# A change to a kernel

A Trainium2 kernel in Tile. Each change is traced through the code before it is run; then its result is given, and at the end why.

## The inputs

From the reference program:

~~~python
D_MODEL = 1024
BATCH = 1
SEQ = 256
DEPTH = 2
MLA_HEADS = 6
MLA_Q_RANK = 384
MLA_KV_RANK = 256
MLA_NOPE = 64
MLA_ROPE = 32
MLA_QK = MLA_NOPE + MLA_ROPE
MLA_V = 64
DIFF_HEADS = 4
DIFF_QK = 64
DIFF_V = 2 * DIFF_QK
GQA_HEADS = 6
GQA_KV_HEADS = 2
GQA_GROUP = GQA_HEADS // GQA_KV_HEADS
GQA_DIM = 64
GRID_W = 64
Q_BLOCK = 128
ROPE_THETA = 10000.0
EPS = 1e-6
FFN_HIDDEN = -(-(8 * D_MODEL) // (3 * 256)) * 256
IN_SIZES = [
    MLA_Q_RANK, MLA_KV_RANK, MLA_ROPE,
    DIFF_HEADS * 2 * DIFF_QK, DIFF_HEADS * 2 * DIFF_QK, DIFF_HEADS * DIFF_V,
    GQA_HEADS * GQA_DIM, GQA_KV_HEADS * GQA_DIM, GQA_KV_HEADS * GQA_DIM,
]
IN_WIDTH = sum(IN_SIZES)
IN_OFFSETS = [int(v) for v in np.cumsum(IN_SIZES)[:-1]]
MIX_WIDTH = MLA_HEADS * MLA_V + DIFF_HEADS * DIFF_V + GQA_HEADS * GQA_DIM
HEAD_DIM = 64
NA_HEADS = 8
NA_WIDTH = NA_HEADS * HEAD_DIM
NA_KH_MAX = 8
NA_KW = 16
NA_QCOLS = 16
NA_KCOLS = NA_QCOLS + NA_KW
SW_HEADS = 8
SW_KV_HEADS = 2
SW_WINDOW = 128
def setup_inputs(seed=0):
    out = dict(first_inputs(seed))
    for name, value in second_inputs(seed + 1).items():
        if name != "x":
            out[name + "_2"] = value
    return out
def setup_inputs(seed=0):
    import zlib
    import numpy as np
    out = dict(_drawn_inputs(seed))
    spreads = {}
    factors = {'mla_q_norm': 8.0,
     'mla_kv_norm': 8.0,
     'mla_q_gain': 8.0,
     'mla_k_gain': 8.0,
     'diff_q_gain': 4.109,
     'diff_k_gain': 3.832,
     'diff_out_gain': 4.325,
     'gqa_q_gain': 8.0,
     'gqa_k_gain': 8.0,
     'ffn_norm': 3.022,
     'emb_ln_g_2': 7.748,
     'emb_ln_b_2': 7.743,
     'b_gate_2': 34.288,
     'na_rpb_2': 8.0,
     'sw_sink_2': 64.0}
    for name, (base, spread) in spreads.items():
        noise = np.random.default_rng([zlib.crc32(name.encode()), seed]).standard_normal(out[name].shape)
        drawn = base * np.exp(spread * noise) if base else spread * noise
        out[name] = __import__('jax').numpy.asarray(drawn.astype(out[name].dtype))
    for name, factor in factors.items():
        out[name] = (out[name] * factor).astype(out[name].dtype)
    return out
~~~

## The kernel

This version passes the check below. Parts that the changes do not touch are left out, as marked.

~~~python
import math
from contextlib import ExitStack
import numpy as np
import concourse.bacc as bacc
import concourse.bass as bass
import concourse.tile as tile
from concourse import mybir
from concourse.bass_utils import run_bass_kernel_spmd
F32 = mybir.dt.float32
F32R = mybir.dt.float32r
I32 = mybir.dt.int32
AF = mybir.ActivationFunctionType
OP = mybir.AluOpType
AX = mybir.AxisListType.X
PSUM = bass.MemoryType.PSUM
D = 1024
L = 2
FF = 2816
FFE = 3584
NE = 8
EPS = 1e-6
LN_EPS = 1e-5
ALPHA = (2 * L) ** 0.25
NEG = -1e30
SLOTS = 128
# ... lines 26 to 47 left out
TABS = _o
CST_W = dict(ident=128, ltri=128, ones=128, iota=128, tie=64)
CST_O = {}
# ... lines 51 to 56 left out
UAHEAD = 9
W1 = (1.0, 0.75, 0.8, 1.0)
W2 = (1.12, 1.12)
class Feed:
    def __init__(self, nc, wsp, rings):
        self.nc, self.wsp, self.rings = nc, wsp, rings
        self.units, self.pieces = [], []
        self.raws, self.tiles = {}, {}
        self.nu = self.np = 0
    def plan(self, W, nk, c0, n, cap=1024, ring="r1", off=0):
# ... lines 67 to 70 left out
        for u in range(0, nk, kk):
            kn = min(kk, nk - u)
            self.units.append((W[u * 128:(u + kn) * 128, c0:c0 + n], kn, n, ring))
            for s in range(0, kn, sk):
                m = min(sk, kn - s)
                self.pieces.append((len(self.units) - 1, s, m, n))
                out.append((len(self.pieces) - 1, off + u + s, m))
        return out
    def load(self, upto):
        while self.nu < min(upto, len(self.units)):
            ap, kn, n, ring = self.units[self.nu]
            if ring not in self.rings:
                return
            raw = self.rings[ring].tile([128, kn, n], F32, name="raw", tag="raw")
            self.nc.sync.dma_start(raw, ap.rearrange("(k p) n -> p k n", p=128))
            self.raws[self.nu] = raw
            self.nu += 1
    def split(self, upto):
        while self.np < min(upto, len(self.pieces)):
            u, s, m, n = self.pieces[self.np]
            self.load(u + UAHEAD)
            if u not in self.raws:
                return
            raw = self.raws[u]
            hi = self.wsp.tile([128, m, n], F32R, name="whi", tag="whi")
            lo = self.wsp.tile([128, m, n], F32R, name="wlo", tag="wlo")
            self.nc.scalar.activation(hi, raw[:, s:s + m], AF.Copy)
            self.nc.vector.tensor_sub(lo, raw[:, s:s + m], hi.bitcast(F32))
# ... lines 99 to 103 left out
def drain(g):
    for _ in g:
        pass
class Fill:
    def __init__(self, gen):
        self.gen, self.spent, self.due, self.done, self.held = gen, 0.0, 0.0, set(), False
    def step(self):
# ... lines 111 to 115 left out
        if isinstance(c, str):
            self.done.add(c)
# ... lines 118 to 124 left out
        self.held = False
        self.due = max(self.due, self.spent)
    def drive(self, main, each):
        for _ in main:
# ... lines 129 to 131 left out
def build(tc, T, out, stop=None):
    with ExitStack() as ctx:
        _build(ctx, tc, T, out, stop)
def _build(ctx, tc, T, out, stop):
    nc = tc.nc
    V, S, P, G = nc.vector, nc.scalar, nc.tensor, nc.gpsimd
    cst = ctx.enter_context(tc.tile_pool(name="cst", bufs=1))
    ring = ctx.enter_context(tc.tile_pool(name="ring", bufs=5))
    wsp = ctx.enter_context(tc.tile_pool(name="wsp", bufs=5))
    sm = ctx.enter_context(tc.tile_pool(name="sm", bufs=4))
    rings = {"r1": ring}
    feed = Feed(nc, wsp, rings)
    X = cst.tile([128, 2, D], F32, name="X")
    xs = T["x"].rearrange("(t p) d -> p t d", p=128)
    nc.sync.dma_start(X[:, 0], xs[:, 0])
    cc = cst.tile([128, CSTS], F32, name="cc")
    S.dma_start(cc, T["cst"])
    nc.sync.dma_start(X[:, 1], xs[:, 1])
    C = {k: cc[:, CST_O[k]:CST_O[k] + w] for k, w in CST_W.items()}
    ident = C["ident"]
    cols = cst.tile([128, L, COLS], F32, name="cols")
    G.dma_start(cols, T["cols"])
    def col(l, k, i=0):
        o = COL_O[k] + i
        return cols[:, l, o:o + 1]
    def brow(dst, name, off, n):
        src = T[name]
        G.dma_start(dst, bass.AP(tensor=src.tensor, offset=src.offset + off, ap=[[0, 128], [1, n]]))
    rows = {}
    def row(l, k):
        return rows[l][:, ROW_O[k]:ROW_O[k] + ROW_W[k]]
    mhalf = cst.tile([128, 32], F32, name="mhalf")
    V.memset(mhalf, -0.5)
    def rsq(src, mul, add, name):
        shp = list(src.shape)
        n = int(np.prod(shp[1:]))
        t = sm.tile(shp, F32, name=name + "v", tag="rsqv")
        V.tensor_scalar(t, src, mul, add, op0=OP.mult, op1=OP.add)
        r = sm.tile(shp, F32, name=name, tag="rsqr")
        mh = mhalf[:, :n]
        if len(shp) == 3:
            mh = mh.rearrange("p (a b) -> p a b", a=shp[1])
        G.tensor_tensor(r, t, mh, op=OP.pow)
        return r
    def bc(ap, n):
        return ap[:, :, None].to_broadcast(list(ap.shape) + [n])
    def bc4(r, n):
        return r[:, :, :, None].to_broadcast(list(r.shape) + [n])
    def split_t(ps, hi, lo, g=None):
        if g is not None:
            S.activation(hi, ps, AF.Copy, scale=g)
            V.scalar_tensor_tensor(lo, ps, g, hi.bitcast(F32), op0=OP.mult, op1=OP.subtract)
        else:
# ... lines 185 to 196 stand in the diff
            return (act.tile([128, m, 256], F32R, name="th", tag="th", bufs=3),
                    act.tile([128, m, 256], F32R, name="tl", tag="tl", bufs=3))
        def xb_t(src, m, th, tl, t, g=None):
            ps = pp.tile([128, m, 128], F32, name="tps", tag="pp")
            for k in range(m):
                P.transpose(ps[:, k], src[:, k * 128:k * 128 + 128], ident)
            ts = slice(t * 128, t * 128 + 128)
            split_t(ps, th[:, :, ts], tl[:, :, ts], g)
        def xb(src, m, g=None):
            th, tl = tpair(m)
            for t in range(2):
                xb_t(src[:, t], m, th, tl, t, g)
            return th, tl
        def xgain(src, m, gain):
            th, tl = tpair(m)
            for k in range(m):
                ps = pp.tile([128, 256], F32, name="tps", tag="pp")
                for t in range(2):
                    P.transpose(ps[:, t * 128:t * 128 + 128], src[:, t, k * 128:k * 128 + 128], ident)
                split_t(ps, th[:, k], tl[:, k], gain(k))
            return th, tl
        def mm3(ps, xt, k, t, hi, lo, first, last):
            xh, xl = xt
            ts = slice(t * 128, t * 128 + 128)
            P.matmul(ps, xh[:, k, ts], hi, start=first, stop=False)
            P.matmul(ps, xh[:, k, ts], lo, start=False, stop=False)
            P.matmul(ps, xl[:, k, ts], hi, start=False, stop=last)
        def lin(xt, plan, n, evac, mid=None, at=8):
            nk = plan[-1][1] + plan[-1][2]
            cost = 6 * n / 2400
            ps = [pp.tile([128, n], F32, name="mmp", tag="pp") for _ in range(2)]
            if mid is None:
                for i, k0, m in plan:
                    hi, lo = feed.get(i)
                    for j in range(m):
                        k = k0 + j
                        for t in range(2):
                            mm3(ps[t], xt[k // 4], k % 4, t, hi[:, j], lo[:, j], k == 0, k == nk - 1)
# ... lines 235 to 238 left out
            for t in range(2):
                for i, k0, m in plan:
                    hi, lo = feed.get(i, plan[0][0] + 5)
                    for j in range(m):
# ... lines 243 to 245 left out
                        mm3(ps[t], xt()[k // 4], k % 4, t, hi[:, j], lo[:, j], k == 0, k == nk - 1)
# ... lines 247 to 250 left out
        def lin_t(xbs, plans, evac, mid=None, at=4, after=None, before=None):
            ps = [[pp.tile([128, 512], F32, name="mmp", tag="pp") for _ in range(2)] for _ in range(2)]
            nb = len(plans)
            def mm(i, xt, t, k, hi, lo, m):
                for j in range(2):
                    js = slice(j * 512, j * 512 + 512)
                    mm3(ps[j][t], xt, k, t, hi[:, 0, js], lo[:, 0, js], i == 0 and k == 0, i == nb - 1 and k == m - 1)
            nxt = xbs[0]()
            for i, plan in enumerate(plans):
                cur = nxt
                m = len(plan)
                if i < nb - 1 and not (i == 0 and mid):
                    for q, (p, k, _) in enumerate(plan):
                        hi, lo = feed.get(p)
# ... lines 265 to 270 left out
                for t in range(2):
                    for q, (p, k, _) in enumerate(plan):
                        hi, lo = feed.get(p, plan[0][0] + 5)
# ... lines 274 to 289 left out
        def headsq(src, nh, d, name):
            o = sm.tile([128, 2, nh], F32, name=name, tag="hssq")
            m = nh if nh * d <= 512 else nh // 2
            for h in range(0, nh, m):
                j = hd.tile([128, 2, m, d], F32, name="hsq", tag="big")
                S.activation(j, src[:, :, h:h + m], AF.Square)
                V.tensor_reduce(o[:, :, h:h + m], j, axis=AX, op=OP.add)
            return o
        class Norm:
            def __init__(self, i, gname=None, goff=0):
                self.i = i
                self.g = tok([128, D], "ng")
                self.r, self.xg, self.st = [None, None], [None, None], [None, None]
                if i is None:
                    brow(self.g, gname, goff, D)
                else:
                    self.b = tok([128, D], "nb_")
                    brow(self.g, "lnrows", i * 2 * D, D)
                    brow(self.b, "lnrows", (i * 2 + 1) * D, D)
            def part(self, t, j):
                js = slice(j * 512, j * 512 + 512)
                if self.i is None:
                    if j == 0:
                        self.xg[t] = tok([128, D], "xg")
                        self.st[t] = sm.tile([128, 2], F32, name="xss", tag="xss")
                    V.tensor_mul(self.xg[t][:, js], X[:, t, js], self.g[:, js])
                    junk = hd.tile([128, 512], F32, name="junk", tag="big")
                    S.activation(junk, X[:, t, js], AF.Square, accum_out=self.st[t][:, j:j + 1])
                else:
                    if j == 0:
                        self.st[t] = sm.tile([128, 2, 6], F32, name="st", bufs=2)
                    V.bn_stats(self.st[t][:, j], X[:, t, js])
            def norm(self, t):
                if self.i is None:
                    o = sm.tile([128, 1], F32, name="xs1", tag="xs1")
                    V.tensor_add(o, self.st[t][:, 0:1], self.st[t][:, 1:2])
                    self.r[t] = rsq(o, 1.0 / D, EPS, "rx")
                    return
                mv = sm.tile([128, 2], F32, name="mv", bufs=2)
                V.bn_aggr(mv, self.st[t])
                r = rsq(mv[:, 1:2], 1.0, LN_EPS, "lnr")
                for j in range(2):
                    js = slice(j * 512, j * 512 + 512)
                    V.scalar_tensor_tensor(X[:, t, js], X[:, t, js], mv[:, 0:1], self.g[:, js],
                                           op0=OP.subtract, op1=OP.mult)
                for j in range(2):
                    js = slice(j * 512, j * 512 + 512)
                    V.scalar_tensor_tensor(X[:, t, js], X[:, t, js], r, self.b[:, js], op0=OP.mult, op1=OP.add)
            def xpose(self, t):
                if t == 0:
                    self.xt = [tpair(4), tpair(4)]
                src = X[:, t] if self.i is not None else self.xg[t]
                for b in range(2):
                    xb_t(src[:, b * 512:b * 512 + 512], 4, *self.xt[b], t)
            def resid(self, j, t, ps):
                js = slice(j * 512, j * 512 + 512)
                V.tensor_add(X[:, t, js], ps, X[:, t, js])
                self.part(t, j)
            def resid2(self, j, t, ps):
                js = slice(j * 512, j * 512 + 512)
                V.scalar_tensor_tensor(X[:, t, js], X[:, t, js], ALPHA, ps, op0=OP.mult, op1=OP.add)
                self.part(t, j)
        def qkT(q, k=None, kcol=None):
            ps = pp.tile([128, 2, 256], F32, name="qtp", tag="pp")
            srcs = [q] if k is None else [q, k]
            n, w = len(srcs), q(0).shape[-1]
# ... lines 356 to 366 left out
        def scores(q, qi, k, ki, rows_):
            sp = pp.tile([128, 2, 256], F32, name="sps", tag="pp")
            for t in range(2):
                ts = slice(t * 128, t * 128 + 128)
# ... lines 371 to 374 left out
        def softmax_e(sp, sc):
            mx = sm.tile([128, 2], F32, name="mx")
# ... lines 377 to 380 left out
            den = sm.tile([128, 2], F32, name="den")
# ... lines 382 to 387 left out
        def softmax_b(sp, bias, sink=None):
            e = hd.tile([128, 2, 258], F32, name="E2", tag="E", bufs=4)
            mx = sm.tile([128, 2], F32, name="mx")
# ... lines 391 to 398 left out
            den = sm.tile([128, 2], F32, name="den")
# ... lines 400 to 456 left out
        def rope(dst, src, tbl, nh, ng, f, pair=False):
# ... lines 458 to 515 left out
        PM = plan_moe(feed, T)
        def ffn(N, plan, M, evac, rstd):
            h = [tok([128, 2, n], "h") for _, n in FC]
            up, down = plan
            def hb(k0, m):
                th, tl = tpair(m)
                for t in range(2):
# ... lines 523 to 526 left out
                    ts = slice(t * 128, t * 128 + 128)
# ... lines 528 to 530 left out
            for ci, (c0, n) in enumerate(FC):
# ... lines 532 to 539 left out
                if ci == 0:
                    drain(lin(lambda: N.xt, up[ci][0], n, evg, lambda: N.xpose(1), 4 if rstd else 8))
                else:
                    drain(lin(N.xt, up[ci][0], n, evg))
                if ci == len(FC) - 1:
                    x0 = xbs[0]()
                drain(lin(N.xt, up[ci][1], n, evu))
            drain(lin_t([lambda: x0] + xbs[1:], down, evac, after=M.norm, before=lambda: M.xpose(0)))
# ... lines 548 to 550 left out
        def layer1(l, N):
# ... lines 552 to 562 left out
            def small():
                lv = row(l, "lam").rearrange("p (a b d) -> p a b d", a=2, b=2)
                lp = sm.tile([128, 2, 64], F32, name="lp", bufs=1)
                V.tensor_mul(lp, lv[:, :, 0], lv[:, :, 1])
                ls = sm.tile([128, 2], F32, name="ls", bufs=1)
                V.tensor_reduce(ls, lp, axis=AX, op=OP.add)
                le = sm.tile([128, 2], F32, name="le", bufs=1)
                S.activation(le, ls, AF.Exp)
                V.tensor_sub(nlam, le[:, 1:2], le[:, 0:1])
                V.tensor_scalar(nlam, nlam, 1.0, -linit, op0=OP.mult, op1=OP.add)
                V.tensor_mul(mcol, col(l, "gq"), col(l, "gk"))
                V.tensor_scalar(dcol, col(l, "dout"), 1.0 - linit, None, op0=OP.mult)
# ... lines 575 to 581 left out
            drain(lin(lambda: N.xt, p["gq"], 384, ev(gq), lambda: N.xpose(1), 4 if l else 8))
            drain(lin(N.xt, p["gkv"], 256, ev(gkv)))
# ... lines 584 to 594 left out
            drain(lin(N.xt, p["cq"], 384, ev(cq)))
# ... lines 596 to 620 left out
            st = {}
# ... lines 622 to 691 left out
            def msm(h):
                return lambda o: softmax_e(scores(o, 0, o, 1, slice(0, 96)), st["sq"][h // 3][:, :, h % 3])
# ... lines 694 to 697 left out
            oss = sm.tile([128, 2, 4], F32, name="oss", bufs=1)
            def dqk(h):
                hs = slice(h * 128, h * 128 + 128)
                return lambda: qkT(lambda t: st["dq"][:, t, hs], lambda t: st["dk"][:, t, hs])
            def dsm(h):
                def f(o):
                    es = [softmax_e(scores(o, 0, o, 1, slice(m * 64, m * 64 + 64)),
                                    st["sdq"][:, :, h * 2 + m]) for m in range(2)]
                    (e0, r0), (e1, r1) = es
                    c1_ = sm.tile([128, 2], F32, name="c1_")
                    V.tensor_scalar(c1_, r1, nlam, None, op0=OP.mult)
                    for t in range(2):
                        V.tensor_scalar(e0[:, t], e0[:, t], r0[:, t:t + 1], None, op0=OP.mult)
                        V.scalar_tensor_tensor(e0[:, t], e1[:, t], c1_[:, t:t + 1], e0[:, t], op0=OP.mult, op1=OP.add)
                    return e0, None
                return f
            def dfin(h):
                mh = mixb[:, :, h * 128:h * 128 + 128]
                def f(o, _):
                    j = hd.tile([128, 2, 128], F32, name="oj", tag="PT")
                    for t in range(2):
                        S.activation(j[:, t], o[:, t], AF.Square, accum_out=oss[:, t, h:h + 1])
                    S.activation(mh, o, AF.Copy)
                    ro = rsq(oss[:, :, h], 1.0 / 128, EPS, "ro")
                    V.tensor_mul(mh, mh, bc(ro, 128))
                return f
            heads = [Head(dqk(h), dsm(h), lambda k, h=h: st["dv"][:, k, h * 128:h * 128 + 128], 128, dfin(h))
# ... lines 725 to 729 left out
            M = st["M"] = Norm(None, "ffn", l * D)
            drain(st["wo"])
            return M
        def mixer(l, N):
            p = P2[l]
            def evs(dst, sc=1.0):
                def f(t, ps):
                    S.activation(dst[:, t], ps, AF.Copy, scale=sc)
                return f
            sq = tok([128, 2, 4, 2, 64], "sqp")
            def evq(t, ps):
                S.activation(sq[:, t].rearrange("p i v d -> p v i d"), ps.rearrange("p (v i d) -> p v i d", v=2, i=4),
                             AF.Copy, scale=0.125)
            skv = tk2([128, 2, 256], "skv")
            nq, nk = tok([128, 2, 512], "nq"), tok([128, 2, 512], "nk")
            drain(lin(lambda: N.xt, p["sq"], 512, evq, lambda: N.xpose(1)))
            drain(lin(N.xt, p["skv"], 256, evs(skv)))
            swm = tk2([128, 2, 256], "swm")
            G.dma_start(swm, T["swm"])
            skr = act.tile([128, 2, 2, 64], F32, name="skr", tag="gkr")
            V.tensor_copy(skr, skv[:, :, :128].rearrange("p t (h d) -> p t h d", h=2))
            for src, nh in ((sq.rearrange("p t i v d -> p t (i v) d"), 8), (skr, 2)):
                a = src[:, :, :, :16]
                t1 = hd.tile([128, 2, nh, 16], F32, name="pr1", tag="big")
                t2 = hd.tile([128, 2, nh, 16], F32, name="pr2", tag="big")
                V.tensor_mul(t1, a, TB["sc"][:, :, None].to_broadcast([128, 2, nh, 16]))
                for hf in range(2):
                    V.tensor_mul(t2[:, :, :, hf * 8:hf * 8 + 8], src[:, :, :, 8 - hf * 8:16 - hf * 8],
                                 TB["ss"][:, :, None, hf * 8:hf * 8 + 8].to_broadcast([128, 2, nh, 8]))
                V.tensor_add(a, t1, t2)
            mixn, mixs = tok([128, 2, 512], "mixn"), tok([128, 2, 512], "mixs")
            gts = []
            def gates(c):
                bg = tk2([128, 512], "bg")
                brow(bg, "b_gate_2", l * 2048 + c * 512, 512)
                gt = tok([128, 2, 512], "gt")
                gts.append(gt)
                yield from lin(N.xt, p["g"][c], 512, lambda t, ps: V.tensor_add(gt[:, t], ps, bg))
            bx = {}
            def fill1():
                yield from lin(N.xt, p["nq"], 512, evs(nq, 0.125))
                yield from lin(N.xt, p["nk"], 512, evs(nk))
                yield "na"
                yield from lin(N.xt, p["nv"], 512, evs(nv))
# ... lines 774 to 781 left out
            for _ in range(3):
# ... lines 783 to 785 left out
            def fin(dst):
                return lambda o, rs: V.tensor_mul(dst, o, bc(rs, dst.shape[-1]))
            def sqk(i, v):
                def f():
                    if kT[0] is None:
                        kT[0] = qkT(lambda t: skr[:, t].rearrange("p h d -> p (h d)"))
                    if v == 0:
                        kT.append(qkT(lambda t: sq[:, t, i].rearrange("p v d -> p (v d)")))
                    return kT[-1]
                return f
            def ssm(h, v):
                return lambda o: softmax_b(scores(o, 0, kT[0], 0, slice(v * 64, v * 64 + 64)), swm,
                                           sink[:, l, h:h + 1])
# ... lines 799 to 801 left out
            nv = tok([128, 2, 512], "nv")
            fill.drive(pipe.run(heads), W2[0])
            qk = {}
            def nqk(pr, v):
                def f():
                    if v == 0:
                        ps_ = slice(pr * 128, pr * 128 + 128)
                        qk[pr] = qkT(lambda t: nq[:, t, ps_], lambda t: nk[:, t, ps_])
                    bias = hd.tile([128, 2, 256], F32, name="nab", tag="nab")
                    G.dma_start(bias, T["nab"][l, pr * 2 + v].rearrange("(t p) k -> p t k", p=128))
                    return qk[pr], bias
                return f
            def nsm(v):
                return lambda o: softmax_b(scores(o[0], 0, o[0], 1, slice(v * 64, v * 64 + 64)), o[1])
# ... lines 816 to 818 left out
            fill.until("na")
            fill.drive(pipe.run(heads[:4]), W2[1])
            fill.until("|nv")
            fill.drive(pipe.run(heads[4:]), W2[1])
            fill.drive(pipe.flush(), W2[1])
            while fill.step():
                pass
            for c in range(2, 4):
                S.activation(gts[c], gts[c], AF.Sigmoid)
            def ev_s(j, t, ps):
                V.tensor_mul(gts[2 + j][:, t], gts[2 + j][:, t], ps)
            def ev_n(j, t, ps):
                V.tensor_mul(gts[j][:, t], gts[j][:, t], ps)
                V.tensor_add(gts[j][:, t], gts[j][:, t], gts[2 + j][:, t])
            g = lin_t([lambda: bx["s"]], p["bs"], ev_s)
            for i, _ in enumerate(g):
                if i == 1:
                    bx["n"] = xb(mixn, 4)
                    if l == L - 1:
                        c2.close()
                        open_ring2()
                    for c in range(2):
                        S.activation(gts[c], gts[c], AF.Sigmoid)
            ut = [tpair(4) for _ in range(2)]
            def ux(b, t):
                xb_t(gts[b][:, t], 4, *ut[b], t)
            drain(lin_t([lambda: bx["n"]], p["bn"], ev_n, before=lambda: ux(0, 0)))
            def second():
                ux(1, 0)
                ux(1, 1)
                return ut[1]
            M = Norm(1 + 2 * l)
            drain(lin_t([lambda: ut[0], second], p["out"], M.resid2, mid=lambda: ux(0, 1), at=2, after=M.norm,
                        before=lambda: M.xpose(0)))
            return M
# ... lines 854 to 865 stand in the diff
                N.part(t, j)
            N.norm(t)
        N.xpose(0)
        for l in range(L):
            M = layer1(l, N)
            N = Norm(None, "attn", D) if l == 0 else Norm(0)
            ffn(M, P1[l]["ffn"], N, N.resid, True)
            if stop == f"a{l}":
                return emit()
        if stop == "emb":
            N.xpose(1)
            return emit()
        for l in range(L):
            M = mixer(l, N)
            if stop == f"m{l}":
                M.xpose(1)
                return emit()
            if l == 0:
                N = Norm(2)
                ffn(M, P2[0]["ffn"], N, N.resid2, False)
# ... lines 886 to 942 stand in the diff
    Wg, Wu, Wd = T["moe_w_gate_2"], T["moe_w_up_2"], T["moe_w_down_2"]
    plans = {}
    n0 = len(feed.units)
# ... lines 946 to 952 stand in the diff
        plans["d", e, c] = plan(Wd[e, c * 512:c * 512 + 512], 4, 0, D)
    for i, (e, c) in enumerate(ORDER):
        plans["u", e, c] = [plan(W[e], 8, c * 512, 512) for W in (Wg, Wu)]
        if i:
# ... lines 957 to 1005 stand in the diff
                for t in range(2):
                    P.transpose(ps[:, j, t * 128:t * 128 + 128], Gm[:, t, j].bitcast(F32), ident)
            S.activation(GT, ps, AF.Copy)
            cs = mo.tile([128, 2], F32, name="cs", bufs=2)
            ps = pp.tile([128, 2], F32, name="csp", tag="pp")
            for j in range(2):
                for t in range(2):
                    P.matmul(ps[:, j:j + 1], Gm[:, t, j].bitcast(F32), comb[:, t, e0 + j:e0 + j + 1],
                             start=t == 0, stop=t == 1)
            V.tensor_copy(cs, ps)
            return xg, GT, cs
        disp = {}
# ... lines 1018 to 1024 stand in the diff
                for p, k0, m in plans["u", e, c][i]:
                    hi, lo = feed.get(p)
                    for j in range(m):
                        k = k0 + j
                        a, b = (x[k // 4][:, k % 4, o:o + SLOTS] for x in xg)
                        P.matmul(ps[:, i], a, hi[:, j], start=k == 0, stop=False)
                        P.matmul(ps[:, i], a, lo[:, j], start=False, stop=False)
                        P.matmul(ps[:, i], b, hi[:, j], start=False, stop=k == 7)
            sg = mo.tile([128, 512], F32, name="sg", bufs=2)
            S.activation(sg, ps[:, 0], AF.Silu)
            V.tensor_mul(sg, ps[:, 1], sg)
            return sg
        dn = {}
        def down(e, c, h):
            tp = pp.tile([128, 4, 128], F32, name="htp", tag="pp")
            for k in range(4):
                P.transpose(tp[:, k], h[:, k * 128:k * 128 + 128], ident)
            hh = mo.tile([128, 4, 128], F32R, name="hh", bufs=2)
            hl = mo.tile([128, 4, 128], F32R, name="hl", bufs=2)
            split_t(tp, hh, hl)
            if c == 0:
                dn[e] = dnp.tile([128, 2, 512], F32, name="dn")
            for p, k, _ in plans["d", e, c]:
                hi, lo = feed.get(p)
                st, sp = c == 0 and k == 0, c == NC - 1 and k == 3
                for j in range(2):
                    js = slice(j * 512, j * 512 + 512)
                    P.matmul(dn[e][:, j], hh[:, k], hi[:, 0, js], start=st, stop=False)
                    P.matmul(dn[e][:, j], hh[:, k], lo[:, 0, js], start=False, stop=False)
                    P.matmul(dn[e][:, j], hl[:, k], hi[:, 0, js], start=False, stop=sp)
            if c == NC - 1:
                _, GT, cs = disp[e // 2]
                yh = feed.wsp.tile([128, 2, 512], F32R, name="whi", tag="whi")
                yl = feed.wsp.tile([128, 2, 512], F32R, name="wlo", tag="wlo")
                for j in range(2):
                    split_t(dn[e][:, j], yh[:, j], yl[:, j], cs[:, e % 2:e % 2 + 1])
                for t in range(2):
                    g = GT[:, e % 2, t * 128:t * 128 + 128]
                    for j in range(2):
                        ps = pp.tile([128, 512], F32, name="yp", tag="pp")
                        P.matmul(ps, g, yh[:, j], start=True, stop=False)
                        P.matmul(ps, g, yl[:, j], start=False, stop=True)
                        V.tensor_add(Y[:, t, j * 512:j * 512 + 512], Y[:, t, j * 512:j * 512 + 512], ps)
# ... lines 1068 to 1100 stand in the diff
    c, s = np.cos(ang).astype(np.float32), np.sin(ang).astype(np.float32)
    return np.concatenate([c, c], 1), np.concatenate([-s, s], 1)
def _constants():
    p = np.arange(256)
    mc, ms = _rope_tab(p, 32, 10000.0)
    dc, ds = _rope_tab(p, 64, 10000.0)
    rc, rs = _rope_tab(p // 64, 32, 10000.0)
    cc, cs = _rope_tab(p % 64, 32, 10000.0)
    sc, ss = _rope_tab(p, 16, 500000.0)
    tab = np.concatenate([mc, ms, dc, ds, rc, cc, rs, cs, sc, ss], 1).astype(np.float32)
    tab = np.ascontiguousarray(tab.reshape(2, 128, TABS).transpose(1, 0, 2))
    i = np.arange(128)
    e = np.arange(NE)
    tie = np.broadcast_to((e[None, :] < e[:, None]).reshape(1, 64), (128, 64))
    cst = np.concatenate([np.eye(128), (i[:, None] < i[None, :]), np.ones((128, 128)),
                          np.broadcast_to(i[None], (128, 128)), tie], 1).astype(np.float32)
    q, k = p[:, None], p[None, :]
    swm = np.where(np.abs(q - k) <= 128, 0.0, NEG).astype(np.float32)
    swm = np.ascontiguousarray(swm.reshape(2, 128, 256).transpose(1, 0, 2))
    return tab, cst, swm
def _swap(a, f):
    n = a.shape[-1]
    return a.reshape(a.shape[:-1] + (n // (2 * f), 2, f))[..., ::-1, :].reshape(a.shape)
def _colmajor(a):
    n = a.shape[-1]
    m = -(-n // 128)
    b = np.zeros(a.shape[:-1] + (m * 128,), np.float32)
    b[..., :n] = a
    return np.moveaxis(b.reshape(a.shape[:-1] + (m, 128)), -1, 0)
def prepare(I):
    I = {k: np.asarray(v) for k, v in I.items()}
    tab, cst, swm = _constants()
    A = {}
    mq, mk = I["mla_q_gain"][:, 64:], I["mla_k_gain"][:, 64:]
    A["rows"] = np.concatenate([
        mq, _swap(mq, 16), mk, _swap(mk, 16),
# ... lines 1137 to 1139 left out
    A["sink"] = I["sw_sink_2"]
    pad = np.ones((L, 64), np.float32)
# ... lines 1142 to 1147 left out
    for l in range(L):
        lns += [(I["ln1_g_2"][l], I["ln1_b_2"][l]), (I["ln2_g_2"][l], I["ln2_b_2"][l])]
    A["lnrows"] = np.stack([np.stack(g) for g in lns])
# ... lines 1151 to 1154 left out
    st = np.clip(c - 8, 0, 48)
    ok = (c[None, :] >= st[:, None]) & (c[None, :] < st[:, None] + 16)
    A["nab"] = np.where(ok, I["na_rpb_2"][:, :, dr, dc], np.float32(NEG)).astype(np.float32)
    A["tab"], A["cst"], A["swm"] = tab, cst, swm
# ... lines 1159 to 1162 left out
    for k in ("ffn_w_gate_2", "ffn_w_up_2", "ffn_w_down_2", "moe_router_2", "moe_w_gate_2", "moe_w_up_2",
# ... lines 1164 to 1166 left out
def kernel(**inputs):
    A = prepare(inputs)
    nc = bacc.Bacc("TRN2", target_bir_lowering=False, num_devices=1)
    T = {k: nc.dram_tensor(f"{k}_dram", a.shape, mybir.dt.from_np(a.dtype), kind="ExternalInput").ap()
         for k, a in A.items()}
    out = nc.dram_tensor("out_0_dram", (256, D), F32, kind="ExternalOutput").ap()
    with tile.TileContext(nc) as tc:
        build(tc, T, out)
    res = run_bass_kernel_spmd(nc, [{f"{k}_dram": a for k, a in A.items()}], core_ids=[0])
    return res.results[0]["out_0_dram"].reshape(1, 256, D)
~~~

## The check

Each version is built for the chip and then run in the instruction-level simulator with its race detector on. The run must end, and the outputs must be finite and agree with the reference within bounds. A version can fail by a data race, a semaphore race, a deadlock, NaN or inf, wrong values, a read of memory that it has not written, or a refusal by the build. The simulator fills memory that was never written with NaN and refuses most reads of bytes that still belong to an earlier tile. Tile gives a tile its slot at its first write; tiles of one tag take their slots in the order in which the code first writes them, while other ready work may be reordered; a deadlock over slots is found when the kernel is built.

## Change 1, to the kernel above

~~~diff
--- before.py
+++ after.py
@@ -185,12 +185,14 @@
             S.activation(hi, ps, AF.Copy)
             V.tensor_sub(lo, ps, hi.bitcast(F32))
     with ExitStack() as c1:
-        act = c1.enter_context(tc.tile_pool(name="act", bufs=1))
+        tokp = c1.enter_context(tc.tile_pool(name="tokp", bufs=11))
+        c3 = c1.enter_context(ExitStack())
+        act = c3.enter_context(tc.tile_pool(name="act", bufs=1))
         c2 = c1.enter_context(ExitStack())
         hd = c2.enter_context(tc.tile_pool(name="hd", bufs=3, side="right"))
-        pp = c1.enter_context(tc.tile_pool(name="pp", bufs=8, space=PSUM))
+        pp = c3.enter_context(tc.tile_pool(name="pp", bufs=8, space=PSUM))
         def tok(shape, name):
-            return act.tile(shape, F32, name=name, tag="tok", bufs=11)
+            return tokp.tile(shape, F32, name=name, tag="tok")
         def tk2(shape, name):
             return act.tile(shape, F32, name=name, tag="tk2", bufs=5)
         def tpair(m):
@@ -854,12 +856,15 @@
         def emit():
             G.dma_start(out.rearrange("(t p) d -> p t d", p=128), X)
         def open_ring2():
-            rings["r2"] = ctx.enter_context(tc.tile_pool(name="ring2", bufs=5, side="right"))
+            rings["r2"] = c1.enter_context(tc.tile_pool(name="ring2", bufs=5, side="right"))
+        wr = cst.tile([128, 8, NE], F32, name="wr")
+        G.dma_start(wr, T["moe_router_2"].rearrange("(k p) e -> p k e", p=128))
+        C["wr"] = wr
         N = Norm(None, "attn", 0)
-        tab = cst.tile([128, 2, TABS], F32, name="tab")
+        tab = act.tile([128, 2, TABS], F32, name="tab")
         G.dma_start(tab, T["tab"])
         TB = {k: tab[:, :, TAB_O[k]:TAB_O[k] + w] for k, w in TAB_W.items()}
-        sink = cst.tile([128, L, 8], F32, name="sink")
+        sink = act.tile([128, L, 8], F32, name="sink")
         brow(sink, "sink", 0, L * 8)
         for t in range(2):
             for j in range(2):
@@ -886,57 +891,7 @@
                 if stop == "b0":
                     N.xpose(1)
                     return emit()
-        M.xpose(1)
-        R = route(tc, nc, T, M.xt, C, cst, pp)
-    moe(ctx, tc, nc, T, out, X, R, C, sm, feed, split_t, rsq, PM)
-def route(tc, nc, T, xt, C, mo, pp):
-    V, S, P = nc.vector, nc.scalar, nc.tensor
-    wr = mo.tile([128, 8, NE], F32, name="wr")
-    S.dma_start(wr, T["moe_router_2"].rearrange("(k p) e -> p k e", p=128))
-    lp = pp.tile([128, 2, NE], F32, name="lgp", tag="pp")
-    for t in range(2):
-        ts = slice(t * 128, t * 128 + 128)
-        for k in range(8):
-            P.matmul(lp[:, t], xt[k // 4][0][:, k % 4, ts].bitcast(F32), wr[:, k], start=k == 0, stop=False)
-            P.matmul(lp[:, t], xt[k // 4][1][:, k % 4, ts].bitcast(F32), wr[:, k], start=False, stop=k == 7)
-    lg = mo.tile([128, 2, NE], F32, name="lg")
-    V.tensor_copy(lg, lp)
-    rank = mo.tile([128, 2, NE], F32, name="rank")
-    for t in range(2):
-        cmp = mo.tile([128, NE, NE], F32, name="cmp")
-        eq = mo.tile([128, NE, NE], F32, name="eq")
-        other = lg[:, t][:, None].to_broadcast([128, NE, NE])
-        mine = lg[:, t][:, :, None].to_broadcast([128, NE, NE])
-        V.tensor_tensor(cmp, other, mine, op=OP.is_gt)
-        V.tensor_tensor(eq, other, mine, op=OP.is_equal)
-        V.tensor_mul(eq, eq, C["tie"].rearrange("p (a b) -> p a b", a=NE))
-        V.tensor_add(cmp, cmp, eq)
-        V.tensor_reduce(rank[:, t], cmp, axis=AX, op=OP.add)
-    sel = mo.tile([128, 2, NE], F32, name="sel")
-    V.tensor_scalar(sel, rank, 1.5, None, op0=OP.is_lt)
-    mx = mo.tile([128, 2], F32, name="lmx")
-    V.tensor_reduce(mx, lg, axis=AX, op=OP.max)
-    comb = mo.tile([128, 2, NE], F32, name="comb")
-    V.tensor_sub(comb, lg, mx[:, :, None].to_broadcast([128, 2, NE]))
-    S.activation(comb, comb, AF.Exp)
-    V.tensor_mul(comb, comb, sel)
-    den = mo.tile([128, 2], F32, name="lden")
-    V.tensor_reduce(den, comb, axis=AX, op=OP.add)
-    V.reciprocal(den, den)
-    V.tensor_mul(comb, comb, den[:, :, None].to_broadcast([128, 2, NE]))
-    cp = pp.tile([128, 3, NE], F32, name="cntp", tag="pp")
-    P.matmul(cp[:, 0], C["ltri"], sel[:, 0], start=True, stop=True)
-    P.matmul(cp[:, 1], C["ones"], sel[:, 0], start=True, stop=False)
-    P.matmul(cp[:, 1], C["ltri"], sel[:, 1], start=False, stop=True)
-    P.matmul(cp[:, 2], C["ones"], sel[:, 0], start=True, stop=False)
-    P.matmul(cp[:, 2], C["ones"], sel[:, 1], start=False, stop=True)
-    pos = mo.tile([128, 3, NE], F32, name="pos")
-    V.tensor_copy(pos, cp)
-    cmax = mo.tile([128, 1], F32, name="cmax")
-    V.tensor_reduce(cmax, pos[:, 2], axis=AX, op=OP.max)
-    cmi = mo.tile([128, 1], I32, name="cmi")
-    V.tensor_copy(cmi, cmax)
-    return sel, comb, pos, cmi
+        moe(c1, c3, tc, T, out, X, M, C, cst, sm, tokp, tk2, act, pp, feed, split_t, rsq, PM)
 NC = FFE // 512
 ORDER = [(e, c) for e in range(NE) for c in range(NC)]
 def plan_moe(feed, T):
@@ -946,7 +901,7 @@
     def plan(W, nk, c0, n):
         out = []
         for k in range(0, nk, 2048 // n):
-            ring = "r2" if (len(feed.units) - n0) % 9 < 5 else "r3"
+            ring = "r2" if (len(feed.units) - n0) % 7 < 5 else "r3"
             out += feed.plan(W[k * 128:], 2048 // n, c0, n, 2048, ring, k)
         return out
     def down(e, c):
@@ -957,49 +912,113 @@
             down(*ORDER[i - 1])
     down(*ORDER[-1])
     return plans
-def moe(ctx, tc, nc, T, out, X, R, C, sm, feed, split_t, rsq, plans):
+def moe(ctx, c3, tc, T, out, X, M, C, cst, sm, tokp, tk2, act, pp, feed, split_t, rsq, plans):
+    nc = tc.nc
     V, S, P, G = nc.vector, nc.scalar, nc.tensor, nc.gpsimd
     ident = C["ident"]
-    sel, comb, pos, cmi = R
-    ring3 = ctx.enter_context(tc.tile_pool(name="ring3", bufs=4))
-    feed.rings["r3"] = ring3
+    def small(shape, name):
+        return cst.tile(shape, F32, name=name)
+    wh = cst.tile([128, 8, NE], F32R, name="wh")
+    wl = cst.tile([128, 8, NE], F32R, name="wl")
+    split_t(C["wr"], wh, wl)
+    Xs = [[tokp.tile([128, D], F32R, name="xs", tag="tok") for _ in range(2)] for _ in range(2)]
+    M.xpose(1)
+    for t in range(2):
+        S.activation(Xs[0][t], X[:, t], AF.Copy)
+    lt = pp.tile([NE, 256], F32, name="lgt", tag="pp")
+    for k in range(8):
+        xh, xl = (x[:, k % 4] for x in M.xt[k // 4])
+        P.matmul(lt, wh[:, k], xh, start=k == 0, stop=False)
+        P.matmul(lt, wh[:, k], xl, start=False, stop=False)
+        P.matmul(lt, wl[:, k], xh, start=False, stop=k == 7)
+    for t in range(2):
+        V.tensor_sub(Xs[1][t], X[:, t], Xs[0][t].bitcast(F32))
+    ls = tk2([NE, 256], "lgs")
+    S.activation(ls, lt, AF.Copy)
+    lp = pp.tile([128, 2, NE], F32, name="lgp", tag="pp")
+    for t in range(2):
+        P.transpose(lp[:, t], ls[:, t * 128:t * 128 + 128], ident[:NE, :NE])
+    lg = small([128, 2, NE], "lg")
+    V.tensor_copy(lg, lp)
+    cmp, eq = (tk2([128, 2, NE, NE], n) for n in ("cmp", "eq"))
+    other = lg[:, :, None, :].to_broadcast([128, 2, NE, NE])
+    mine = lg[:, :, :, None].to_broadcast([128, 2, NE, NE])
+    V.tensor_tensor(cmp, other, mine, op=OP.is_gt)
+    V.tensor_tensor(eq, other, mine, op=OP.is_equal)
+    V.tensor_mul(eq, eq, C["tie"].rearrange("p (a b) -> p a b", a=NE)[:, None].to_broadcast([128, 2, NE, NE]))
+    V.tensor_add(cmp, cmp, eq)
+    rank = small([128, 2, NE], "rank")
+    V.tensor_reduce(rank, cmp, axis=AX, op=OP.add)
+    sel = small([128, 2, NE], "sel")
+    V.tensor_scalar(sel, rank, 1.5, None, op0=OP.is_lt)
+    cp = pp.tile([128, 3, NE], F32, name="cntp", tag="pp")
+    P.matmul(cp[:, 0], C["ltri"], sel[:, 0], start=True, stop=True)
+    P.matmul(cp[:, 1], C["ones"], sel[:, 0], start=True, stop=False)
+    P.matmul(cp[:, 1], C["ltri"], sel[:, 1], start=False, stop=True)
+    P.matmul(cp[:, 2], C["ones"], sel[:, 0], start=True, stop=False)
+    P.matmul(cp[:, 2], C["ones"], sel[:, 1], start=False, stop=True)
+    pos = small([128, 3, NE], "pos")
+    V.tensor_copy(pos, cp)
+    comb = small([128, 2, NE], "comb")
+    cmi = cst.tile([128, 1], I32, name="cmi")
+    Y = X
+    def weights():
+        mx = small([128, 2], "lmx")
+        V.tensor_reduce(mx, lg, axis=AX, op=OP.max)
+        V.tensor_sub(comb, lg, mx[:, :, None].to_broadcast([128, 2, NE]))
+        S.activation(comb, comb, AF.Exp)
+        V.tensor_mul(comb, comb, sel)
+        den = small([128, 2], "lden")
+        V.tensor_reduce(den, comb, axis=AX, op=OP.add)
+        V.reciprocal(den, den)
+        V.tensor_mul(comb, comb, den[:, :, None].to_broadcast([128, 2, NE]))
+        cmax = small([128, 1], "cmax")
+        V.tensor_reduce(cmax, pos[:, 2], axis=AX, op=OP.max)
+        V.tensor_copy(cmi, cmax)
+        for t in range(2):
+            S.activation(Y[:, t], X[:, t], AF.Copy, scale=ALPHA)
     ring = feed.rings["r1"]
+    def onehot(Gm, e0, iota):
+        for j in range(2):
+            e = e0 + j
+            for t in range(2):
+                V.tensor_scalar(Gm[:, t, j], iota, pos[:, t, e:e + 1], sel[:, t, e:e + 1],
+                                op0=OP.is_equal, op1=OP.mult)
+    def gather(e0, Gm, pp):
+        pool, tag = (ring, "raw") if e0 % 4 else (tokp, "tok")
+        xg = [[pool.tile([128, 4, 2 * SLOTS], F32R, name="xg", tag=tag) for _ in range(2)] for _ in range(2)]
+        for i in range(2):
+            for k in range(0, 8, 2):
+                ps = pp.tile([128, 2, 256], F32, name="xgp", tag="pp")
+                for j in range(2):
+                    for t in range(2):
+                        P.matmul(ps[:, j], Xs[i][t][:, (k + j) * 128:(k + j) * 128 + 128],
+                                 Gm[:, t].rearrange("p e s -> p (e s)"), start=t == 0, stop=t == 1)
+                dst = xg[i][k // 4][:, k % 4:k % 4 + 2]
+                if k % 4:
+                    V.tensor_copy(dst, ps)
+                else:
+                    S.activation(dst, ps, AF.Copy)
+        return xg
+    Gm = act.tile([128, 2, 2, SLOTS], F32R, name="Gm", tag="tk2", bufs=5)
+    onehot(Gm, 0, C["iota"])
+    first = [gather(0, Gm, pp)]
+    c3.close()
+    feed.rings["r3"] = ctx.enter_context(tc.tile_pool(name="ring3", bufs=2))
+    feed.load(feed.nu + UAHEAD)
     mo = ctx.enter_context(tc.tile_pool(name="mo", bufs=1))
     gu = ctx.enter_context(tc.tile_pool(name="gu", bufs=2, space=PSUM))
     dnp = ctx.enter_context(tc.tile_pool(name="dnp", bufs=1, space=PSUM))
     pp = ctx.enter_context(tc.tile_pool(name="pp2", bufs=2, space=PSUM))
-    Xh = mo.tile([128, 2, D], F32R, name="Xh")
-    Xl = mo.tile([128, 2, D], F32R, name="Xl")
-    for t in range(2):
-        S.activation(Xh[:, t], X[:, t], AF.Copy)
-        V.tensor_sub(Xl[:, t], X[:, t], Xh[:, t].bitcast(F32))
-    Y = X
-    for t in range(2):
-        V.tensor_scalar(Y[:, t], X[:, t], ALPHA, None, op0=OP.mult)
     def experts(base):
         iota = C["iota"]
         if base:
             iota = mo.tile([128, SLOTS], F32, name="iota2")
             V.tensor_scalar(iota, C["iota"], float(base), None, op0=OP.add)
-        def dispatch(e0):
+        def dispatch(e0, got=None):
             Gm = mo.tile([128, 2, 2, SLOTS], F32R, name="Gm")
-            for j in range(2):
-                e = e0 + j
-                for t in range(2):
-                    V.tensor_scalar(Gm[:, t, j], iota, pos[:, t, e:e + 1], sel[:, t, e:e + 1],
-                                    op0=OP.is_equal, op1=OP.mult)
-            if e0 % 4:
-                xg = [[ring.tile([128, 4, 2 * SLOTS], F32R, name="xg", tag="raw") for _ in range(2)] for _ in range(2)]
-            else:
-                xg = [[mo.tile([128, 4, 2 * SLOTS], F32R, name="xg", bufs=4) for _ in range(2)] for _ in range(2)]
-            for src, dst, eng in ((Xh, xg[0], 0), (Xl, xg[1], 1)):
-                for k in range(0, 8, 2):
-                    ps = pp.tile([128, 2, 256], F32, name="xgp", tag="pp")
-                    for j in range(2):
-                        for t in range(2):
-                            P.matmul(ps[:, j], src[:, t, (k + j) * 128:(k + j) * 128 + 128],
-                                     Gm[:, t].rearrange("p e s -> p (e s)"), start=t == 0, stop=t == 1)
-                    S.activation(dst[k // 4][:, k % 4:k % 4 + 2], ps, AF.Copy)
+            onehot(Gm, e0, iota)
+            xg = got or gather(e0, Gm, pp)
             GT = mo.tile([128, 2, 256], F32R, name="GT", bufs=2)
             ps = pp.tile([128, 2, 256], F32, name="gtp", tag="pp")
             for j in range(2):
@@ -1018,7 +1037,7 @@
         if base:
             plans.update(plan_moe(feed, T))
         def up(e, c):
-            xg, _, _ = disp[e // 2]
+            xg = disp[e // 2][0]
             o = (e % 2) * SLOTS
             ps = gu.tile([128, 2, 512], F32, name="gup")
             for i in range(2):
@@ -1068,33 +1087,42 @@
         pend = None
         for e, c in ORDER:
             if e == 0 and c == 0:
-                disp[0] = dispatch(0)
+                disp[0] = dispatch(0) if base else (first[0],)
             if e % 2 and c == NC - 2 and e < NE - 1:
                 disp[e // 2 + 1] = dispatch(e + 1)
             h = up(e, c)
+            if not base and e == 0 and c == 0:
+                weights()
+                disp[0] = dispatch(0, first.pop())
             if pend is not None:
                 down(*pend)
             pend = (e, c, h)
+        if not base:
+            for j in range(2):
+                gb.append(mo.tile([128, D], F32, name="gb", bufs=2))
+                src = T["lnrows"]
+                S.dma_start(gb[j], bass.AP(tensor=src.tensor, offset=src.offset + (8 + j) * D,
+                                           ap=[[0, 128], [1, D]]))
         down(*pend)
+    gb = []
     experts(0)
     rv = nc.values_load(cmi[0:1, 0:1], min_val=0, max_val=256)
     with tc.If(rv > SLOTS):
         experts(SLOTS)
-    mv = sm.tile([128, 2, 2], F32, name="mv", bufs=2)
     for t in range(2):
         st = sm.tile([128, 2, 6], F32, name="st", bufs=2)
         for j in range(2):
             V.bn_stats(st[:, j], Y[:, t, j * 512:j * 512 + 512])
-        V.bn_aggr(mv[:, t], st)
-    r = rsq(mv[:, :, 1], 1.0, LN_EPS, "lnr")
-    gb = mo.tile([128, 2, D], F32, name="gb2", tag="Xh")
-    src = T["lnrows"]
-    S.dma_start(gb, bass.AP(tensor=src.tensor, offset=src.offset + 4 * 2 * D, ap=[[0, 128], [1, 2 * D]]))
-    for t in range(2):
-        V.tensor_scalar(Y[:, t], Y[:, t], mv[:, t, 0:1], r[:, t:t + 1], op0=OP.subtract, op1=OP.mult)
-        V.tensor_mul(Y[:, t], Y[:, t], gb[:, 0])
-        V.tensor_add(Y[:, t], Y[:, t], gb[:, 1])
-        nc.sync.dma_start(out[t * 128:t * 128 + 128], Y[:, t])
+        mv = sm.tile([128, 2], F32, name="mv", bufs=2)
+        V.bn_aggr(mv, st)
+        r = rsq(mv[:, 1:2], 1.0, LN_EPS, "lnr")
+        for j in range(2):
+            js = slice(j * 512, j * 512 + 512)
+            V.scalar_tensor_tensor(Y[:, t, js], Y[:, t, js], mv[:, 0:1], gb[0][:, js], op0=OP.subtract, op1=OP.mult)
+        for j in range(2):
+            js = slice(j * 512, j * 512 + 512)
+            V.scalar_tensor_tensor(Y[:, t, js], Y[:, t, js], r, gb[1][:, js], op0=OP.mult, op1=OP.add)
+            nc.sync.dma_start(out[t * 128:t * 128 + 128, js], Y[:, t, js])
 def _rope_tab(pos, dim, theta):
     inv = (1.0 / (np.float32(theta) ** (np.arange(0, dim, 2, dtype=np.float32) / np.float32(dim)))).astype(np.float32)
     ang = pos.astype(np.float32)[:, None] * inv[None, :]
~~~

### Trace

1. The diff, in order.
 - `tok` moves to its own pool `tokp` (11 slots of 4 KiB). `act` and `pp` go into a new stack `c3`, above `tokp`.
 - `ring2` is entered in `c1`. `wr` is loaded into `cst` at the start. `tab` and `sink` move to `act`.
 - `route` is removed; `moe` is now called inside `c1`.
 - The ring pattern changes from 5 of 9 to 5 of 7, and `ring3` from 4 buffers to 2.
 - `moe` computes transposed logits `lt` with split router weights, then ranks, `pos`, and a first gather in the old `pp`. It then closes `c3` and opens `ring3`, `mo`, `gu`, `dnp` and `pp2`.
 - `weights()` is delayed until after the first `up`. `gb` loads at the end of `experts(0)`. The last layer norm goes by halves.

2. Pool nesting: does a pool close beneath a live one? The call is `moe(c1, c3, ...)` and the parameter list begins `ctx, c3`, so `ctx` inside `moe` is `c1`. The left side holds cst, ring, wsp, sm, tokp, act. `c3.close()` removes `pp`, then `act`, leaving `tokp` on top; `ring3` and `mo` follow. On the right, `hd` left with `c2.close()` before `open_ring2()` at `l == L - 1`. `c1` then unwinds pp2, dnp, gu, mo, ring3, ring2, tokp. The order nests.

3. Is anything in `act` used after `c3.close()`? `tab` and `sink` serve the layers and `ssm`. `M.xt` is read by the `lt` matmuls and by nothing printed later. The early `Gm` is read only by `gather(0, Gm, pp)`. `ls`, `cmp` and `eq` end at the rank. `Xs` and the first `xg` are in `tokp`, which stays.

4. PSUM: the old `pp` held 8 banks. After closing, `gu` takes 2×2, `dnp` 2 and `pp2` 2, which is 8. Each gather tile `[128,2,256]` fills one 2 KiB bank. In it, group j=0 finishes before j=1 begins with `start=t == 0`. The Trainium skill's PSUM page says a first matmul clears the bank's written bits but not the data, so the completed half remains.

5. Router algebra. `lt` is `[8,256]`: stationary `wh[:, k]` `[128,8]`, moving `xh` `[128,256]`, k=0..7, three products with start at k=0 and stop on the last of k=7. `wr` is written by its DMA and `wh`/`wl` by `split_t`. Evacuation goes to `ls` by ScalarE, which may read PSUM. Each transpose takes `[8,128]` with `ident[:NE, :NE]` and writes `lp[:, t]` `[128,8]`. The dropped low×low product is second order, as in `mm3`.

6. Does the joined ranking swap axes? `other` varies on the last axis and `mine` on the third; `tie[mine, other]` is other < mine. The reduction on X counts those ahead of `mine`. With three free dimensions the shapes `[128,2,8,8]` match those that `rope` tables use in `mixer`. For two equal top logits, the lower index gets rank 0 and the higher rank 1. Correct.

7. Do the `small` tiles share a slot? They are made in one `return` line, but carry distinct names. `dn[e] = dnp.tile(..., name="dn")` already depends on the name, there being no plain variable. lg, rank, sel, pos, comb, lmx, lden and cmax are distinct.

8. Slots in `tokp`: 4 for `Xs`, 4 for the `xg` of e0=0, leaving 3. `gather(4)` runs at e=3, c=5 and wants 4. The first `xg` is last read by `up(1, 6)`, traced well before, so its four slots come free. Older `tok` tiles (gates, norm rows) have all their readers traced before `Xs`. Inside `tc.If` the e0=0 gather finds the old ones free. In `tk2` (5), only ls, cmp, eq and Gm are new. No cycle appears.

9. `UAHEAD` 9 against 7 slots: could a load block its own consumer? Unit 7 (r2) needs unit 0's slot. Its DMA waits on the sync queue, while unit 0's splits run on ScalarE and VectorE and need no later load. Order per tag follows unit order: 5 r2, 2 r3, 5 r2. Before `ring3` opens, `load` returns at the first r3 unit; afterwards it resumes. Units per round: 56×(4+2)=336, a multiple of 7, and all are consumed before `tc.If`; the second plan starts with its own `n0`. It costs stalls, not a hang.

10. Delayed `weights()`: who needs it first? `disp[0] = (first[0],)` serves `up(0,0)` through `[0]`. Then `weights()` writes `comb` and `cmi`, and `dispatch(0, first.pop())` refills `Gm` and builds GT and cs. `down(0,0)` comes after `up(0,1)`, and the triple is unpacked only at c=6. `cmi` is read by `values_load` after `experts(0)`. `Y = X` is scaled by ALPHA after `Xs` and the transposes have read X; later gathers use `Xs`. The first `V.tensor_add` into Y follows.

11. Engines: `V.tensor_copy(dst, ps)` has one PSUM input and an SBUF F32R output; ScalarE takes the other half. The gathered values are one-hot selections of already rounded ones. GpSimd receives no new PSUM operand.

12. Final norm: (Y−mean)·g, then ·r + b, equals the old form. `gb[j]` reads offsets 8D and 9D, the old 4·2·D and its following row. `gb` is bound before `experts(0)`, and each tile is filled once. Each output DMA follows the write of its half through tracked dependencies.

13. Space. Against the old MoE phase: +44 KiB tokp, −16 ring3, −16 Xh/Xl, −16 xg, +8 gb = +4 KiB. From this, `tab` (2×352×4 = 2816 bytes) and `sink` (64 bytes) leave `cst`; wh/wl (512) replace cmp/eq (512). Net growth is about 1.2 KiB. The visible parts are roughly X 8, cc 2.25, ring 20, wsp 40, tokp 44, ring2 40, ring3 16, gb 8 and other mo 18.6, or about 197 KiB; `cols` and `sm` widths rest on omitted lines. The Trainium skill's SBUF page gives about 208 KiB usable; an exact total cannot be formed. In the layer phase `tok`, `tab` and `sink` only change pool.

14. No step ends in a fault. The riskiest new access is the first gather's `xg` read after `c3.close()`; it is closed by the `tokp` allocation in `pool, tag = (ring, "raw") if e0 % 4 else (tokp, "tok")`. The remaining doubt is the unformed space total. The forecast is a pass.

Verdict before the run: it passes the check (chance of passing: 77 in 100).

### Result

The version passed the check.

## Why change 1 passed

A near version deadlocked:

~~~text
DeadlockException: Deadlock detected!
Tile xg_20502 (needed by I-20494, BassTileConditionalBlock from kernel.py::1110) is waiting for a slot of tag 'tok' of pool 'tokp' (bufs=11); only 5 of that tag's slots are held (by gb_20413, xs_11792, xs_11793, xs_11794, xs_11795), but this control-flow block can't start until as many are free as its body uses.
If the tiles on a line above must be live at the same time, raise bufs= for their tag or give some of them another tag.
  line 1201, in kernel: with tile.TileContext(nc) as tc:
~~~

From that version to this one:

~~~diff
--- before.py
+++ after.py
@@ -862,8 +862,8 @@
         C["wr"] = wr
         N = Norm(None, "attn", 0)
-        tab = cst.tile([128, 2, TABS], F32, name="tab")
+        tab = act.tile([128, 2, TABS], F32, name="tab")
         G.dma_start(tab, T["tab"])
         TB = {k: tab[:, :, TAB_O[k]:TAB_O[k] + w] for k, w in TAB_W.items()}
-        sink = cst.tile([128, L, 8], F32, name="sink")
+        sink = act.tile([128, L, 8], F32, name="sink")
         brow(sink, "sink", 0, L * 8)
         for t in range(2):
@@ -934,5 +934,5 @@
     for t in range(2):
         V.tensor_sub(Xs[1][t], X[:, t], Xs[0][t].bitcast(F32))
-    ls = cst.tile([NE, 256], F32, name="lgs")
+    ls = tk2([NE, 256], "lgs")
     S.activation(ls, lt, AF.Copy)
     lp = pp.tile([128, 2, NE], F32, name="lgp", tag="pp")
@@ -1003,5 +1003,5 @@
     Gm = act.tile([128, 2, 2, SLOTS], F32R, name="Gm", tag="tk2", bufs=5)
     onehot(Gm, 0, C["iota"])
-    first = gather(0, Gm, pp)
+    first = [gather(0, Gm, pp)]
     c3.close()
     feed.rings["r3"] = ctx.enter_context(tc.tile_pool(name="ring3", bufs=2))
@@ -1088,5 +1088,5 @@
         for e, c in ORDER:
             if e == 0 and c == 0:
-                disp[0] = (first,) if not base else dispatch(0)
+                disp[0] = dispatch(0) if base else (first[0],)
             if e % 2 and c == NC - 2 and e < NE - 1:
                 disp[e // 2 + 1] = dispatch(e + 1)
@@ -1094,5 +1094,5 @@
             if not base and e == 0 and c == 0:
                 weights()
-                disp[0] = dispatch(0, first)
+                disp[0] = dispatch(0, first.pop())
             if pend is not None:
                 down(*pend)
@@ -1100,5 +1100,5 @@
         if not base:
             for j in range(2):
-                gb.append(mo.tile([128, D], F32, name="gb") if j else tokp.tile([128, D], F32, name="gb", tag="tok"))
+                gb.append(mo.tile([128, D], F32, name="gb", bufs=2))
                 src = T["lnrows"]
                 S.dma_start(gb[j], bass.AP(tensor=src.tensor, offset=src.offset + (8 + j) * D,
~~~

The likeliest place to break is `tokp` at `tc.If(rv > SLOTS)`. Its 11 slots must serve the four `Xs` tiles, read again by the body's gathers, and the body's own `xg` tiles: `gather(0)` and `gather(4)` allocate four each.

The message gives, in short, what decides here: this control-flow block cannot start until enough slots of the tag are free for its whole body. In the near version `gb_20413` came from `tokp.tile([128, D], F32, name="gb", tag="tok")`. It is loaded before the block and read by the final norm after it, so it cannot be released first. Five slots held leave 6, and the block waits for ever.

In the passing version `gb.append(mo.tile([128, D], F32, name="gb", bufs=2))` puts both rows in `mo`, leaving only the four `Xs` held and 7 free.

The body's count is not printed. The two runs suggest that 7 free slots are enough and 6 are not. The message lists no `xg` as held, so `first.pop()` is not shown to matter. A build deadlock yields no program.

On a chip. No chip run of this version is shown, and a pass in the simulator leaves that open.

The trace in hindsight. Step 8 came nearest: it counted four `Xs` plus four `xg`, "leaving 3", and looked at the gather inside the block. It considered only "the e0=0 gather" there, not the body's slots as one reservation, and step 12 placed `gb` only by its binding and fill. So the margin of 7 free slots against 6 was not seen. Step 14 named the first gather's tiles after `c3.close()`, a real risk that `tokp` closes. The recount agrees: 336 units, 8 PSUM banks, 1216 bytes of growth. Step 13's total rests partly on left-out widths of `cols` and `sm`; the build settles that the space fits. Step 9 leans on the left-out splitting lines of `Feed.plan`; the pass settles that no ring deadlock occurs.

To carry over. When a tile loaded before a `tc.If` and read after it is put under a tag that the block's body also uses, subtract its slot from those free for the whole body, not only for its first request.
